# A change to a kernel

A Trainium2 kernel in Tile. Each change is traced through the code before it is run; then its result is given, and at the end why.

## The reference

~~~python
import jax, jax.numpy as jnp
from jax import lax
import numpy as np
D_MODEL = 1024
BATCH = 1
SEQ = 1024
DEPTH = 1
HEAD_DIM = 64
ATTN_HEADS = 8
ATTN_KV_HEADS = 2
ATTN_GROUP = ATTN_HEADS // ATTN_KV_HEADS
RET_HEADS = 8
ATTN_WIDTH = ATTN_HEADS * HEAD_DIM
KV_WIDTH = ATTN_KV_HEADS * HEAD_DIM
RET_WIDTH = RET_HEADS * HEAD_DIM
MIX_WIDTH = ATTN_WIDTH + RET_WIDTH
IN_PROJ = ATTN_WIDTH + 2 * KV_WIDTH + 4 * RET_WIDTH
WINDOW = 128
BLOCK = 128
RET_CHUNK = 128
ROPE_THETA = 10000.0
D_FF = -(-8 * D_MODEL // (3 * 256)) * 256
EPS = 1e-6
NEG_INF = -1e30
kernel_name = "hymba_swa_retention_encoder_block"
def rms_norm(x, w):
    xf = x.astype(jnp.float32)
    y = xf * lax.rsqrt(jnp.mean(xf * xf, axis=-1, keepdims=True) + EPS)
    return (y * w.astype(jnp.float32)).astype(x.dtype)
def rope(x, pos):
    d = x.shape[-1]
    inv_freq = ROPE_THETA ** (-jnp.arange(0, d, 2, dtype=jnp.float32) / d)
    ang = pos[:, None] * inv_freq[None, :]
    cos = jnp.concatenate([jnp.cos(ang), jnp.cos(ang)], -1)[None, :, None, :]
    sin = jnp.concatenate([jnp.sin(ang), jnp.sin(ang)], -1)[None, :, None, :]
    xf = x.astype(jnp.float32)
    x1, x2 = xf[..., : d // 2], xf[..., d // 2:]
    rot = jnp.concatenate([-x2, x1], axis=-1)
    return (xf * cos + rot * sin).astype(x.dtype)
def windowed_gqa_sink(q, k, v, sink):
    B, S, H, D = q.shape
    nb = S // BLOCK
    pad = ((0, 0), (BLOCK, BLOCK), (0, 0), (0, 0))
    kp = jnp.pad(k, pad).reshape(B, nb + 2, BLOCK, ATTN_KV_HEADS, D)
    vp = jnp.pad(v, pad).reshape(B, nb + 2, BLOCK, ATTN_KV_HEADS, D)
    kb = jnp.concatenate([kp[:, :-2], kp[:, 1:-1], kp[:, 2:]], axis=2)
    vb = jnp.concatenate([vp[:, :-2], vp[:, 1:-1], vp[:, 2:]], axis=2)
    qb = q.reshape(B, nb, BLOCK, ATTN_KV_HEADS, ATTN_GROUP, D)
    scale = D ** -0.5
    s = jnp.einsum('bnqkgd,bnjkd->bnkgqj', qb, kb).astype(jnp.float32) * scale
    q_pos = jnp.arange(nb)[:, None] * BLOCK + jnp.arange(BLOCK)[None, :]
    k_pos = jnp.arange(nb)[:, None] * BLOCK - BLOCK + jnp.arange(3 * BLOCK)[None, :]
    valid = (jnp.abs(q_pos[:, :, None] - k_pos[:, None, :]) <= WINDOW) \
        & (k_pos >= 0)[:, None, :] & (k_pos < S)[:, None, :]
    s = jnp.where(valid[None, :, None, None], s, NEG_INF)
    sink_l = sink.astype(jnp.float32).reshape(ATTN_KV_HEADS, ATTN_GROUP)[None, None, :, :, None, None]
    m = jnp.maximum(jnp.max(s, axis=-1, keepdims=True), sink_l)
    p = jnp.exp(s - m)
    p = p / (jnp.sum(p, axis=-1, keepdims=True) + jnp.exp(sink_l - m))
    o = jnp.einsum('bnkgqj,bnjkd->bnqkgd', p.astype(v.dtype), vb)
    return o.reshape(B, S, H * D)
def retention_direction(q, k, v, log_gamma, strict):
    B, H, S, D = q.shape
    C = RET_CHUNK
    nc = S // C
    qc = q.reshape(B, H, nc, C, D)
    kc = k.reshape(B, H, nc, C, D)
    vc = v.reshape(B, H, nc, C, D)
    idx = jnp.arange(C, dtype=jnp.float32)
    diff = idx[:, None] - idx[None, :]
    mask = diff > 0 if strict else diff >= 0
    lg = log_gamma[:, None, None]
    dmat = jnp.where(mask[None], jnp.exp(lg * jnp.maximum(diff, 0.0)[None]), 0.0)
    xi = jnp.exp(log_gamma[:, None] * (idx + 1.0)[None])
    zeta = jnp.exp(log_gamma[:, None] * (C - 1.0 - idx)[None])
    g_chunk = jnp.exp(log_gamma * C)[None, :, None, None]
    inner = jnp.einsum('bhcnd,bhcmd->bhcnm', qc, kc) * dmat[None, :, None]
    out_inner = jnp.einsum('bhcnm,bhcme->bhcne', inner, vc)
    kv = jnp.einsum('bhcmd,bhcme->bhcde', kc * zeta[None, :, None, :, None], vc)
    def step(r, kv_c):
        return g_chunk * r + kv_c, r
    _, states = lax.scan(step, jnp.zeros((B, H, D, D), jnp.float32), jnp.moveaxis(kv, 2, 0))
    states = jnp.moveaxis(states, 0, 2)
    cross = jnp.einsum('bhcnd,bhcde->bhcne', qc * xi[None, :, None, :, None], states)
    return (out_inner + cross).reshape(B, H, S, D)
def bidirectional_retention(q, k, v, log_fwd, log_bwd):
    fwd = retention_direction(q, k, v, log_fwd, False)
    bwd = retention_direction(jnp.flip(q, 2), jnp.flip(k, 2), jnp.flip(v, 2), log_bwd, True)
    return fwd + jnp.flip(bwd, 2)
def setup_inputs(seed: int = 0) -> dict:
    key = jax.random.key(seed)
    ks = jax.random.split(key, 16)
    f32 = jnp.float32
    nrm = lambda k, shape, fan_in: jax.random.normal(k, shape, f32) * fan_in ** -0.5
    base_decay = np.log(1.0 - 2.0 ** (-5.0 - np.arange(RET_HEADS))).astype(np.float32)
    base_decay = jnp.asarray(base_decay)[None, :]
    return {
        "x": jax.random.normal(ks[0], (BATCH, SEQ, D_MODEL), f32),
        "attn_norm_w": 1.0 + 0.02 * jax.random.normal(ks[1], (DEPTH, D_MODEL), f32),
        "w_in": nrm(ks[2], (DEPTH, D_MODEL, IN_PROJ), D_MODEL),
        "q_norm_w": 1.0 + 0.02 * jax.random.normal(ks[3], (DEPTH, HEAD_DIM), f32),
        "k_norm_w": 1.0 + 0.02 * jax.random.normal(ks[4], (DEPTH, HEAD_DIM), f32),
        "attn_sink": 0.5 * jax.random.normal(ks[5], (DEPTH, ATTN_HEADS), f32),
        "ret_log_decay_fwd": base_decay * (1.0 + 0.05 * jax.random.normal(ks[6], (DEPTH, RET_HEADS), f32)),
        "ret_log_decay_bwd": base_decay * (1.0 + 0.05 * jax.random.normal(ks[7], (DEPTH, RET_HEADS), f32)),
        "ret_norm_w": 1.0 + 0.02 * jax.random.normal(ks[8], (DEPTH, RET_WIDTH), f32),
        "w_out": nrm(ks[9], (DEPTH, MIX_WIDTH, D_MODEL), MIX_WIDTH),
        "ffn_norm_w": 1.0 + 0.02 * jax.random.normal(ks[10], (DEPTH, D_MODEL), f32),
        "w_gate": nrm(ks[11], (DEPTH, D_MODEL, D_FF), D_MODEL),
        "w_up": nrm(ks[12], (DEPTH, D_MODEL, D_FF), D_MODEL),
        "w_down": nrm(ks[13], (DEPTH, D_FF, D_MODEL), D_FF),
    }
def reference(x, attn_norm_w, w_in, q_norm_w, k_norm_w, attn_sink, ret_log_decay_fwd,
              ret_log_decay_bwd, ret_norm_w, w_out, ffn_norm_w, w_gate, w_up, w_down):
    B, S, _ = x.shape
    pos = jnp.arange(S, dtype=jnp.float32)
    split_at = np.cumsum([ATTN_WIDTH, KV_WIDTH, KV_WIDTH, RET_WIDTH, RET_WIDTH, RET_WIDTH]).tolist()
    h = x
    for l in range(DEPTH):
        n = rms_norm(h, attn_norm_w[l])
        proj = n @ w_in[l]
        aq, ak, av, rq, rk, rv, rg = jnp.split(proj, split_at, axis=-1)
        aq = rope(rms_norm(aq.reshape(B, S, ATTN_HEADS, HEAD_DIM), q_norm_w[l]), pos)
        ak = rope(rms_norm(ak.reshape(B, S, ATTN_KV_HEADS, HEAD_DIM), k_norm_w[l]), pos)
        av = av.reshape(B, S, ATTN_KV_HEADS, HEAD_DIM)
        y_attn = windowed_gqa_sink(aq, ak, av, attn_sink[l])
        rq = rope(rq.reshape(B, S, RET_HEADS, HEAD_DIM), pos)
        rk = rope(rk.reshape(B, S, RET_HEADS, HEAD_DIM), pos) * (HEAD_DIM ** -0.5)
        rv = rv.reshape(B, S, RET_HEADS, HEAD_DIM)
        to_bhsd = lambda t: jnp.transpose(t, (0, 2, 1, 3)).astype(jnp.float32)
        ret = bidirectional_retention(to_bhsd(rq), to_bhsd(rk), to_bhsd(rv),
                                      -jnp.abs(ret_log_decay_fwd[l].astype(jnp.float32)),
                                      -jnp.abs(ret_log_decay_bwd[l].astype(jnp.float32)))
        ret = jnp.transpose(ret, (0, 2, 1, 3)).astype(h.dtype)
        ret = rms_norm(ret, ret_norm_w[l].reshape(RET_HEADS, HEAD_DIM)).reshape(B, S, RET_WIDTH)
        y_ret = jax.nn.silu(rg) * ret
        h = h + jnp.concatenate([y_attn, y_ret], axis=-1) @ w_out[l]
        m = rms_norm(h, ffn_norm_w[l])
        h = h + (jax.nn.silu(m @ w_gate[l]) * (m @ w_up[l])) @ w_down[l]
    return h
_drawn_inputs = setup_inputs
def setup_inputs(seed=0):
    import zlib
    import numpy as np
    out = dict(_drawn_inputs(seed))
    spreads = {}
    factors = {'attn_norm_w': 2.84,
     'q_norm_w': 8.0,
     'k_norm_w': 8.0,
     'attn_sink': 8.0,
     'ret_norm_w': 6.842,
     'ffn_norm_w': 4.222}
    for name, (base, spread) in spreads.items():
        noise = np.random.default_rng([zlib.crc32(name.encode()), seed]).standard_normal(out[name].shape)
        drawn = base * np.exp(spread * noise) if base else spread * noise
        out[name] = __import__('jax').numpy.asarray(drawn.astype(out[name].dtype))
    for name, factor in factors.items():
        out[name] = (out[name] * factor).astype(out[name].dtype)
    return out
~~~

## The kernel

This version passes the check below. Parts that the changes do not touch are left out, as marked.

~~~python
from contextlib import ExitStack
import numpy as np
import concourse.bass as bass
import concourse.tile as tile
from concourse import mybir
from concourse._compat import with_exitstack
F32 = mybir.dt.float32
F32R = mybir.dt.float32r
AF = mybir.ActivationFunctionType
ALU = mybir.AluOpType
AX = mybir.AxisListType
PSUM = bass.MemoryType.PSUM
P = 128
S = 1024
DM = 1024
# ... lines 16 to 28 stand in the diff
SLOTS = {"kr": 8, "kv": 4, "y": 8, "t1": 2, "t2": 2, "t3": 2, "t4": 2, "t5": 2, "t6": 2, "t7": 3, "t8": 3, "t9": 2}
@with_exitstack
def hymba_block(ctx, tc, x, xT, cst, prm, retw, ffnw, wqkv, wkv, wout, wg, wu, wd, out):
    nc = tc.nc
    ahead = [AHEAD]
    class Engine:
        def __init__(self, eng):
            self.eng = eng
        def __getattr__(self, name):
            fn = getattr(self.eng, name)
            def issue(*args, **kw):
                if not ahead[0]:
                    return fn(*args, **kw)
                with tc.high_priority(ahead[0]):
# ... lines 43 to 48 stand in the diff
    st = ctx.enter_context(tc.tile_pool(name="st", bufs=3))
    pp = ctx.enter_context(tc.tile_pool(name="pp", bufs=1, space=PSUM))
    def f32(ap):
        return ap.bitcast(F32)
    def U(name, tag, dt=F32):
        return up.tile([P, 512], dt, name=name, tag=tag, bufs=SLOTS[tag])
    def mm_ps(name):
        return pp.tile([P, 512], F32, name=name, tag="mm", bufs=MM_BUFS)
    def ax_ps(name):
        return pp.tile([P, 512], F32, name=name, tag="ax", bufs=AX_BUFS)
    def bc(ap, pos, n):
        v = ap.unsqueeze(pos)
        shape = list(v.shape)
        shape[pos] = n
        return v.broadcast_to(shape)
    ident = const.tile([P, P], F32, name="ident")
    cosT = const.tile([P, NT, HD], F32, name="cosT")
    sinT = const.tile([P, NT, HD], F32, name="sinT")
# ... lines 67 to 71 left out
    retw_t = retw_dm[:, 0:512]
    mhalf = const.tile([P, 8], F32, name="mhalf")
    rstd = const.tile([P, 8], F32, name="rstd")
    rstd8 = const.tile([P, 8], F32, name="rstd8")
# ... lines 76 to 85 left out
    A, B, C, D, O = "a", "b", "c", "d", "o"
    src = {(A, 0): wqkv[0], (B, 0): wqkv[1], (A, 1): wqkv[2], (B, 1): wqkv[3], (C, 0): wkv, (D, 0): wqkv[4],
# ... lines 88 to 93 left out
    ffn_first = len(granules)
    for f in range(NF):
        granules += [w[f, i] for w in (wg, wu) for i in range(2)]
        if f % 2:
            granules += [wd[f - 1 + i // 2, i % 2] for i in range(4)]
    seq = []
    for c in chunks:
        n = WIDE if seq else 3
        seq += [(c, t, k) for k in range(8) for t in range(n)] + [(c, t, k) for t in range(n, NT) for k in range(8)]
    W = []
    pos = [0]
    freed = [0]
    hold = [False]
    begun = [0]
    taken = [0]
    banks, done, blocked = {}, set(), set()
    def load_next():
        was, ahead[0] = ahead[0], AHEAD_W
        i = len(W)
        raw = wp.tile([P, 512], F32, name=f"raw{i}", tag="raw", bufs=RAW_BUFS)
# ... lines 114 to 128 stand in the diff
        while n and len(W) < min(len(granules), freed[0] + W_BUFS):
            load_next()
            n -= 1
    def passes(ps, lh, ll, rh, rl, first, last):
        pe.matmul(ps, lh, rh, start=first, stop=False)
        pe.matmul(ps, lh, rl, start=False, stop=False)
        pe.matmul(ps, ll, rh, start=False, stop=last)
    def step():
        c, t, k = seq[pos[0]]
        pos[0] += 1
        per = 2 if c[0] == C else 1
        g = first_granule[c] + k // per
        while len(W) <= g:
            load_next()
        if c == chunks[0] and t == 0:
            split_x(k, 0)
# ... lines 145 to 149 left out
        hi, lo = W[g]
        ahead[0] = 0
        passes(banks[c, t][:, :width], X_hi[:, t, k, :], X_lo[:, t, k, :], hi[:, o:o + width], lo[:, o:o + width],
# ... lines 153 to 156 left out
        if k == 7:
            done.add((c, t))
        if t == NT - 1 and (k + 1) % per == 0:
            freed[0] = g + 1
        if not hold[0] and pos[0] % 2 == 0:
# ... lines 162 to 169 left out
    def fill(n):
        while n and can_step():
            step()
            n -= 1
# ... lines 174 to 181 left out
    def split_x(k, half):
# ... lines 183 to 188 left out
        act.activation(xh, xv, AF.Copy, scale=anw[:, k:k + 1])
        dve.scalar_tensor_tensor(xl, xv, anw[:, k:k + 1], f32(xh), op0=ALU.mult, op1=ALU.subtract)
    def row_rms(t):
# ... lines 192 to 196 left out
        act.activation(xv, xv, AF.Square, accum_out=ssq[:, c])
        dve.tensor_scalar(ssq[:, c], ssq[:, c], 1.0 / DM, EPS, op0=ALU.mult, op1=ALU.add)
        pool.tensor_tensor(rstd[:, c], ssq[:, c], mhalf[:, 0:1], op=ALU.pow)
        dve.tensor_scalar(rstd8[:, c], rstd[:, c], HD ** -0.5, None, op0=ALU.mult)
        dve.scalar_tensor_tensor(r2[:, c], rstd[:, c], 1.0 / HD, rstd[:, c], op0=ALU.mult, op1=ALU.mult)
# ... lines 202 to 206 left out
    hold[0] = True
    fill(24)
    hold[0] = False
# ... lines 210 to 212 left out
    nc.sync.dma_start(idx[:], cst[:, 1792:1796])
    nc.sync.dma_start(cosT[:].rearrange("p t d -> p (t d)"), cst[:, 0:512])
    nc.sync.dma_start(sinT[:].rearrange("p t d -> p (t d)"), cst[:, 512:1024])
    nc.sync.dma_start(ident[:], cst[:, 1408:1536])
    nc.sync.dma_start(retw_t, retw)
    qw, qws, kw, kws = (prmt[:, i * HD:(i + 1) * HD] for i in range(4))
    sink = prmt[:, 256:264]
    l3 = prmt[:, 264:280].rearrange("p (f h) -> p f h", f=2)
    dve.tensor_scalar(ld[:], l3, -1.0, None, op0=ALU.mult)
    dve.tensor_tensor(ld[:], ld[:], l3, op=ALU.min)
    for fb in range(2):
        dve.tensor_scalar(xi[:, :, fb], ld[:, fb, :], idx[:, fb:fb + 1], None, op0=ALU.mult)
        dve.tensor_scalar(ze[:, fb, :], ld[:, fb, :], idx[:, 2 + fb:3 + fb], None, op0=ALU.mult)
    act.activation(xi[:], xi[:], AF.Exp)
    act.activation(ze[:], ze[:], AF.Exp)
    act.activation(gall[:], ld[:], AF.Exp, scale=float(P))
# ... lines 229 to 235 stand in the diff
        a3 = in_v.rearrange("p (h d) -> p h d", d=HD)
        t3 = t2[:, :n].rearrange("p (h d) -> p h d", d=HD)
        if scale is None:
            dve.tensor_tensor(o3, a3, bc(ct, 1, nh), op=ALU.mult)
            sw = in_v.rearrange("p (h s d) -> p h s d", s=2, d=32)[:, :, ::-1, :]
            dve.tensor_tensor(t2[:, :n].rearrange("p (h s d) -> p h s d", s=2, d=32), sw,
                              bc(stb.rearrange("p (s d) -> p s d", s=2), 1, nh), op=ALU.mult)
        else:
            dve.scalar_tensor_tensor(o3, a3, scale, bc(ct, 1, nh), op0=ALU.mult, op1=ALU.mult)
# ... lines 245 to 253 stand in the diff
    dm = retw_dm[:, 512:1024]
    def decay_matrix(g):
        dv = dm.rearrange("p (h n) -> p h n", h=4)
        for h in range(4):
            hh = 4 * g + h
            dve.tensor_scalar(dv[:, h, :], ab[:, 0, :], ld[:, 0, hh:hh + 1], None, op0=ALU.mult)
            dve.scalar_tensor_tensor(dv[:, h, :], ab[:, 1, :], ld[:, 1, hh:hh + 1], dv[:, h, :], op0=ALU.mult, op1=ALU.add)
# ... lines 261 to 280 stand in the diff
            passes(pk[:, j * 256:j * 256 + 256], kh[:, j * P:j * P + P], kl[:, j * P:j * P + P],
                   vh[:, j * 256:j * 256 + 256], vl[:, j * 256:j * 256 + 256], True, True)
        yield
        pkv = pk[:].rearrange("p (j f q e) -> p j f q e", j=2, f=2, q=2)
        for fb in range(2):
            slot = t if fb == 0 else 7 - t
            if slot == 7:
# ... lines 288 to 305 stand in the diff
                if slot < 0:
                    for i in range(2):
# ... lines 308 to 323 stand in the diff
            pe.transpose(pt[:, 256 + j * P:256 + j * P + P], kr[:, j * P:j * P + P], ident[:])
# ... lines 325 to 331 stand in the diff
        bR = [half(2, i).rearrange("p (j q f e) -> p j q f e", j=2, q=2, f=2) for i in range(2)]
# ... lines 333 to 339 stand in the diff
            k0 = 256 + j * P
            f2 = lambda v: v[:, j].rearrange("p q n -> p (q n)")
# ... lines 342 to 354 stand in the diff
        yield
        psI = ax_ps(f"{n}i")
        for h in range(4):
            o = h * P
            pe.matmul(psI[:, o:o + P], sh[:, o:o + P], vhl[:, o:o + P], start=True, stop=False)
            pe.matmul(psI[:, o:o + P], sl[:, o:o + P], vhl[:, o:o + P], start=False, stop=True)
# ... lines 361 to 369 stand in the diff
        dve.tensor_reduce(ss[:], sq.rearrange("p (h e) -> p h e", h=4), AX.X, ALU.add)
# ... lines 371 to 378 stand in the diff
    def go(gen):
        next(gen, None)
    Y = [None] * NT
    BD = None
    old = iter(())
    for g in range(2):
        kvt = [U(f"KV{g}{i}", "kv") for i in range(4)]
        KV = lambda s: kvt[s // 2][:].rearrange("p (s f j e) -> p s f j e", s=2, f=2, j=2)[:, s % 2]
        krv = [U(f"krv{g}{t}", "kr") for t in range(NT)]
        prev = iter(())
        for t in range(NT):
            ps = need((A, g), t)
            gen = kv_phase(g, t, ps, krv[t][:, 0:256], krv[t][:, 256:512], KV)
            go(gen)
            took()
            if g == 0 and t + 3 < NT:
# ... lines 395 to 401 stand in the diff
                decay_matrix(g)
                act_table(AF.Silu)
            if g == 0 and t >= 4:
                if t == 4:
                    BD = up.tile([P, 4, DM], F32R, name="BD", tag="b16", bufs=1)
# ... lines 407 to 413 stand in the diff
        for c in range(NT):
            ps = need((B, g), c)
            if g == 0:
                Y[c] = U(f"Y{c}", "y")
            gen = ret_phase(g, c, ps, krv[c][:, 0:256], vhl, BD, Y[c][:, g * 256:g * 256 + 256])
# ... lines 419 to 435 stand in the diff
    ffnw_t = const.tile([P, DM], F32, name="ffnw_t", tag="c4")
    nc.sync.dma_start(ffnw_t[:], ffnw)
    K = up.tile([P, 4, S], F32R, name="K", tag="b16", bufs=1)
    V = [U(f"V{i}", "kv", F32R) for i in range(4)]
    vview = lambda t: V[t // 2][:].rearrange("p (t g i e) -> p t g i e", t=2, g=2, i=2)[:, t % 2]
    nsink = const.tile([P, 8], F32, name="nsink")
    def key_value(t, ps):
        n = f"k{t}"
        k32 = U(f"{n}k", "t1")
        sq = k32[:, 256:384]
        act.activation(sq, ps[:, 0:P], AF.Square)
        pv = ps[:, P:256].rearrange("p (g e) -> p g e", g=2)
        vv = vview(t)
        act.activation(vv[:, :, 0, :], pv, AF.Copy, scale=rstd[:, t:t + 1])
        a = st.tile([P, 8], F32, name=f"{n}a", tag="hsa")
        b = st.tile([P, 8], F32, name=f"{n}b", tag="hsb")
        kn = k32[:, P:256]
        dve.tensor_tensor(kn.rearrange("p (g d) -> p g d", g=2), ps[:, 0:P].rearrange("p (g d) -> p g d", g=2),
                          bc(kw, 1, 2), op=ALU.mult)
        dve.tensor_reduce(a[:, :2], sq.rearrange("p (h d) -> p h d", d=HD), AX.X, ALU.add)
        dve.tensor_scalar(a[:, :2], a[:, :2], r2[:, t:t + 1], EPS, op0=ALU.mult, op1=ALU.add)
        pool.tensor_tensor(b[:, :2], a[:, :2], mhalf[:, :2], op=ALU.pow)
        dve.scalar_tensor_tensor(vv[:, :, 1, :], pv, rstd[:, t:t + 1], f32(vv[:, :, 0, :]), op0=ALU.mult, op1=ALU.subtract)
        rope(k32[:, :P], kn, cosT[:, t, :], sinT[:, t, :], 2, n)
        kk = k32[:, 0:P].rearrange("p (g d) -> p g d", g=2)
        dve.scalar_tensor_tensor(kk, kk, rstd[:, t:t + 1], bc(b[:, :2], 2, HD), op0=ALU.mult, op1=ALU.mult)
        ks = U(f"{n}ks", "t2")
        ksv = ks[:].rearrange("p (g i r d) -> p g i r d", g=2, i=2, r=2)
        for g in range(2):
            act.activation(ksv[:, g, 0].bitcast(F32R), bc(kk[:, g], 1, 2), AF.Copy)
        yield
        for g in range(2):
            dve.tensor_tensor(ksv[:, g, 1], bc(kk[:, g], 1, 2), ksv[:, g, 0], op=ALU.subtract)
        pt = ax_ps(f"{n}pt")
        for i in range(4):
            pe.transpose(pt[:, i * P:i * P + P], ks[:, i * P:i * P + P], ident[:])
        act.copy(K[:, :, t * P:t * P + P], pt[:].rearrange("p (a n) -> p a n", a=4))
    def query(t, out):
        n = f"q{t}"
        ps = need((D, 0), t)
        q32 = U(f"{n}q", "t1")
        act.activation(q32[:], ps[:], AF.Square)
        yield
        a = st.tile([P, 8], F32, name=f"{n}a", tag="hsa")
        b = st.tile([P, 8], F32, name=f"{n}b", tag="hsb")
        dve.tensor_reduce(a[:], q32[:].rearrange("p (h d) -> p h d", d=HD), AX.X, ALU.add)
        dve.tensor_scalar(a[:], a[:], r2[:, t:t + 1], EPS, op0=ALU.mult, op1=ALU.add)
        add = rope(q32[:], ps[:], cosT[:, t, :], sinT[:, t, :], 8, n, add=False)
# ... lines 484 to 509 stand in the diff
        b0 = max(t - 1, 0)
        nb = min(t + 1, NT - 1) - b0 + 1
        nk = nb * P
        mo = (b0 - (t - 1)) * P
        hs = slice(4 * kv, 4 * kv + 4)
        nm, es, den = (st.tile([P, 4], F32, name=f"{n}{v}", tag=v) for v in ("nm", "es", "den"))
        pr = []
        for j in range(4):
            pss = ax_ps(f"{n}s{j}")
            for i in range(2):
                pe.matmul(pss[:, :nk], qT[kv][:, j * P:j * P + P], K[:, 2 * kv + i, b0 * P:b0 * P + nk],
                          start=i == 0, stop=i == 1)
            sm = U(f"{n}sm{j}", "kr")
            dve.tensor_tensor_reduce(sm[:, :nk], pss[:, :nk], mask[:, mo:mo + nk], 1.0, 3.0e38, ALU.add, ALU.min,
                                     accum_out=nm[:, j:j + 1])
            pr.append(sm)
        dve.tensor_tensor(nm[:], nm[:], nsink[:, hs], op=ALU.min)
        dve.tensor_tensor(es[:], nm[:], sink[:, hs], op=ALU.add)
        yield
        for j in range(4):
            act.activation(pr[j][:, :nk], pr[j][:, :nk], AF.Exp, bias=nm[:, j:j + 1], scale=-1.0,
                           accum_out=den[:, j:j + 1])
            if j == 0:
                act.activation(es[:], es[:], AF.Exp)
        yield
# ... lines 535 to 543 stand in the diff
            pt = ax_ps(f"{n}p{b}")
            for j in range(4):
# ... lines 546 to 570 stand in the diff
        for j in range(4):
# ... lines 572 to 578 stand in the diff
    prev = iter(())
    for t in range(NT):
        ps = need((C, 0), t)
        gen = key_value(t, ps)
        if t == 0:
            dve.tensor_scalar(nsink[:], sink, -1.0, None, op0=ALU.mult)
# ... lines 585 to 593 stand in the diff
    queries = [query(t, qTs[t]) for t in range(NT)]
    pool.tensor_tensor(cosT[:], cosT[:], bc(qw, 1, NT), op=ALU.mult)
    pool.tensor_tensor(sinT[:], sinT[:], bc(qws, 1, NT), op=ALU.mult)
# ... lines 597 to 603 stand in the diff
    yAs = {}
    def group(i):
        if i >= 2 * NT:
            return iter(())
        t, kv = divmod(i, 2)
        if kv == 0:
            yAs[t] = U(f"q{t}yA", "t6")
        return attend(t, kv, qTs[t], yAs[t])
    go(queries[0])
# ... lines 613 to 619 stand in the diff
    for i in range(2 * NT):
        t, kv = divmod(i, 2)
        q = queries[t + 2] if t + 2 < NT else iter(())
        nxt = group(i + 1)
        go(nxt)
        drain(old)
        go(cur)
        go(nxt)
        if kv == 0 and 0 < t and t + 1 < NT:
            go(queries[t + 1])
        go(q)
        go(nxt)
        go(q)
        if kv == 1 and t + 3 < NT:
            go(queries[t + 3])
        if i >= 8:
# ... lines 636 to 639 left out
    hold[0] = False
# ... lines 641 to 644 left out
    def residual(t, ch):
# ... lines 646 to 648 left out
        ps = need((O, ch), t)
        h = U(f"h{t}_{ch}", ("kr", "y")[ch])
        H[t][ch] = h
        dve.tensor_tensor(h[:], ps[:], xr[:], op=ALU.add)
        took()
        sq = U(f"hsq{t}_{ch}", "t9")
        act.activation(sq[:], h[:], AF.Square, accum_out=hss[:, t, ch:ch + 1])
    def norm_rows(t):
        dve.tensor_tensor(hr[:, t:t + 1], hss[:, t, 0:1], hss[:, t, 1:2], op=ALU.add)
        dve.tensor_scalar(hr[:, t:t + 1], hr[:, t:t + 1], 1.0 / DM, EPS, op0=ALU.mult, op1=ALU.add)
        pool.tensor_tensor(hr[:, t:t + 1], hr[:, t:t + 1], mhalf[:, 0:1], op=ALU.pow)
        hn = [U(f"hn{t}_{a}", ("t1", "t2")[a]) for a in range(2)]
        for a in range(2):
            dve.scalar_tensor_tensor(hn[a][:], H[t][a][:], hr[:, t:t + 1], ffnw_t[:, a * 512:a * 512 + 512],
                                     op0=ALU.mult, op1=ALU.mult)
        yield
        for a in range(2):
            pt = ax_ps(f"pm{t}_{a}")
            for j in range(4):
# ... lines 668 to 686 stand in the diff
    def weights(n):
        i = wpos[0]
        wpos[0] += n
        freed[0] = i
        while len(W) < i + n:
            load_next()
        return W[i:i + n]
    def gate_up(f):
        w4 = weights(4)
        for half in range(2):
            ts4 = slice(4 * half, 4 * half + 4)
            pg = mm_ps(f"pg{f}{half}")
            pu = mm_ps(f"pu{f}{half}")
            for ps, w in ((pg, w4[0:2]), (pu, w4[2:4])):
                for k in range(8):
                    wh, wl = w[k // 4]
                    c = slice((k % 4) * P, (k % 4) * P + P)
                    passes(ps[:], wh[:, c], wl[:, c], X_hi[:, ts4, k, :], X_lo[:, ts4, k, :], k == 0, k == 7)
                if f == 0 and half == 0 and ps is pg:
# ... lines 706 to 708 left out
            dve.tensor_tensor(a[:], a[:], pu[:], op=ALU.mult)
            tg = 4 * (f % 2) + 2 * half + 1
            ah, al = U(f"ah{f}{half}", f"t{tg}", F32R), U(f"al{f}{half}", f"t{tg + 1}", F32R)
            act.activation(ah[:], a[:], AF.Copy)
            dve.tensor_tensor(al[:], a[:], f32(ah[:]), op=ALU.subtract)
            AT[f, half] = ah, al
    def down(f0, w4, last):
        for t in range(NT):
            for ch in range(2):
                ps = ax_ps(f"pd{f0}{t}{ch}")
                for i in range(2):
                    ah, al = AT[f0 + i, t // 4]
                    c = slice((t % 4) * P, (t % 4) * P + P)
                    wh, wl = w4[2 * i + ch]
                    passes(ps[:], ah[:, c], al[:, c], wh[:], wl[:], i == 0, i == 1)
                h = H[t][ch]
                dve.tensor_tensor(h[:], h[:], ps[:], op=ALU.add)
# ... lines 726 to 735 stand in the diff
    inv = np.float32(10000.0) ** (-np.arange(0, HD, 2, dtype=np.float32) / np.float32(HD))
    ang = (pos[:, None] * inv[None, :]).astype(np.float32)
    c, s = np.cos(ang), np.sin(ang)
    cos = np.concatenate([c, c], -1).reshape(NT, P, HD).transpose(1, 0, 2).reshape(P, -1)
    sin = np.concatenate([-s, s], -1).reshape(NT, P, HD).transpose(1, 0, 2).reshape(P, -1)
    i = np.arange(P, dtype=np.float32)
    d = i[None, :] - i[:, None]
    mask = np.concatenate([np.where(d >= 0, 0.0, -NEG), np.zeros((P, P)), np.where(d <= 0, 0.0, -NEG)], 1)
    idx = np.stack([i + 1, P - i, P - 1 - i, i], 1)
    return [cos, sin, mask, np.eye(P), np.maximum(d, 0), np.maximum(-d, 0), idx]
def _layout(v):
    f = np.float32
    ktiles = lambda w: w.reshape(8, P, -1)
    w_in = v["w_in"][0]
    cols = lambda a, n: w_in[:, a:a + n]
    rq, rk, rv, rg = 768, 1280, 1792, 2304
# ... lines 752 to 760 left out
    att = wo[:512].reshape(2, 4, HD, DM).transpose(1, 0, 2, 3).reshape(512, DM)
    wo = np.concatenate([att, wo[512:]], 0)
    wout = np.stack([ktiles(wo[:, c * 512:c * 512 + 512]) for c in range(2)])
    ftile = lambda w: w.reshape(2, 4, P, NF, P).transpose(3, 0, 2, 1, 4).reshape(NF, 2, P, 512)
    swap = lambda w: np.concatenate([w[32:], w[:32]])
    qw, kw = v["q_norm_w"][0], v["k_norm_w"][0]
    rows = lambda a: np.broadcast_to(a[None, :], (P, a.shape[0]))
    prm = rows(np.concatenate([qw, swap(qw), kw, swap(kw), v["attn_sink"][0], v["ret_log_decay_fwd"][0],
                               v["ret_log_decay_bwd"][0]]))
    cst = np.concatenate([a.astype(f) for a in _constants()] + [v["attn_norm_w"][0].reshape(8, P).T], 1)
    return {"x": v["x"][0], "xT": v["x"][0].T.reshape(8, P, S), "cst": cst, "prm": prm,
            "retw": rows(v["ret_norm_w"][0]), "ffnw": rows(v["ffn_norm_w"][0]), "wqkv": wqkv, "wkv": wkv, "wout": wout,
            "wg": ftile(v["w_gate"][0]), "wu": ftile(v["w_up"][0]), "wd": v["w_down"][0].reshape(NF, P, 2, 512).transpose(0, 2, 1, 3)}
# ... lines 774 to 788 left out
~~~

## The check

Each version is built for the chip and then run in the instruction-level simulator with its race detector on. The run must end, and the outputs must be finite and agree with the reference within bounds. A version can fail by a data race, a semaphore race, a deadlock, NaN or inf, wrong values, a read of memory that it has not written, or a refusal by the build. The simulator fills memory that was never written with NaN and refuses most reads of bytes that still belong to an earlier tile. Tile gives a tile its slot at its first write; tiles of one tag take their slots in the order in which the code first writes them, while other ready work may be reordered; a deadlock over slots is found when the kernel is built. The race detector takes semaphore waits and drains, with what follows from them, as order. Queue order serves between TensorE's matmuls and transposes, except in the row-tile case below; on another engine it does not order a compute instruction's write after an earlier compute instruction's read, whatever the distance. It also counts as data races, when nothing orders them, two engines on one PSUM bank and 32-partition quadrant, reads included; two matmuls from different row tiles of one tiling mode into one bank and quadrant; and two Pool instructions in which different Q7 cores both read or both write the same 16 partitions, the cores being counted from each operand's start partition. A wait on an engine's compute instruction covers its earlier compute instructions. Most reads of SBUF or PSUM bytes last written under another tensor's name are refused, padding included.

## Change 1, to the kernel above

~~~diff
--- before.py
+++ after.py
@@ -16,13 +16,23 @@
 NT = S // P
 HD = 64
 NF = 22
+NF_RUN = 22
 EPS = 1e-6
 NEG = -1e30
 W_BUFS = 10
 RAW_BUFS = 4
 MM_BUFS = 3
 AX_BUFS = 5
-FILL_A = 5
+W_FIRST = ("pp", "dd") * 4
+W_MID = "ap"
+W_HOLD = "pp"
+W_FFN = "pp"
+ENG = {"a_rope": "d", "r_rope": "d", "a_vz": "d", "a_kh": "a", "a_vh": "a", "a_kl": "d", "a_vl": "d", "a_kv": "a", "scan": "d",
+       "r_vh": "a", "r_Rh": "a", "r_Rl": "p", "r_vl": "p", "r_gw": "p", "r_qkh": "a", "r_bqh": "a", "r_bql": "a",
+       "r_sh": "a", "r_sl": "d", "r_y": "d", "r_sq": "a", "r_yn": "d", "r_yg": "p", "q_rope": "p", "q_n": "d", "q_h": "a",
+       "q_l": "p", "q_T": "a", "p_n": "pppp", "p_h": "a", "o_c": "a", "o_h": "a", "o_l": "p", "y_h": "a", "m_h": "a"}
+FILL = {"A": 5, "Aend": 3, "B1": 2, "B2": 3, "B3": 2, "B4": 1, "C1": 5, "C2": 3, "D0": 4, "D1": 2, "T1": 1, "T2": 1, "T3": 1,
+        "O0": 8, "O1": 4, "O2": 4}
 AHEAD = 0
 AHEAD_W = 0
 WIDE = 1
@@ -43,6 +53,21 @@
                     return fn(*args, **kw)
             return issue
     pe, act, dve, pool = (Engine(e) for e in (nc.tensor, nc.scalar, nc.vector, nc.gpsimd))
+    def on(op):
+        return {"a": act, "d": dve, "p": pool}[ENG[op]]
+    def copy(op, out, in_):
+        eng = on(op)
+        if eng is act:
+            act.activation(out, in_, AF.Copy)
+        elif eng is dve:
+            dve.tensor_copy(out, in_)
+        else:
+            pool.tensor_scalar(out, in_, 1.0, 1.0, op0=ALU.mult, op1=ALU.mult)
+    def square(op, out, in_):
+        if on(op) is act:
+            act.activation(out, in_, AF.Square)
+        else:
+            on(op).tensor_tensor(out, in_, in_, op=ALU.mult)
     const = ctx.enter_context(tc.tile_pool(name="const", bufs=1))
     wp = ctx.enter_context(tc.tile_pool(name="wp", bufs=1))
     up = ctx.enter_context(tc.tile_pool(name="up", bufs=1))
@@ -114,15 +139,15 @@
         hi = wp.tile([P, 512], F32R, name=f"wh{i}", tag="wh", bufs=W_BUFS)
         lo = wp.tile([P, 512], F32R, name=f"wl{i}", tag="wl", bufs=W_BUFS)
         nc.sync.dma_start(raw[:], granules[i])
-        if i < 8 and i % 2:
+        mode = W_FIRST[i] if i < 8 else W_FFN if i >= ffn_first else W_HOLD if hold[0] else W_MID
+        e1, e2 = mode
+        if e1 == "a":
+            act.copy(hi[:], raw[:])
+        elif e1 == "d":
             dve.tensor_copy(hi[:], raw[:])
-            dve.tensor_tensor(lo[:], raw[:], f32(hi[:]), op=ALU.subtract)
-        elif 8 <= i < ffn_first and not hold[0]:
-            act.copy(hi[:], raw[:])
-            pool.tensor_tensor(lo[:], raw[:], f32(hi[:]), op=ALU.subtract)
         else:
             pool.tensor_scalar(hi[:], raw[:], 1.0, 1.0, op0=ALU.mult, op1=ALU.mult)
-            pool.tensor_tensor(lo[:], raw[:], f32(hi[:]), op=ALU.subtract)
+        (dve if e2 == "d" else pool).tensor_tensor(lo[:], raw[:], f32(hi[:]), op=ALU.subtract)
         W.append((hi, lo))
         ahead[0] = was
     def pump(n):
@@ -229,7 +254,7 @@
     g4 = gall[:].rearrange("p f (j two) -> p f j two", two=2)
     for par in range(2):
         dve.tensor_copy(gt[par * 64:par * 64 + 64], g4[par * 64:par * 64 + 64, :, :, par])
-    def rope(outv, in_v, ct, stb, nh, name, scale=None, add=True):
+    def rope(outv, in_v, ct, stb, nh, name, scale=None, add=None):
         t2 = U(f"{name}_t2", "t9")
         n = nh * HD
         o3 = outv.rearrange("p (h d) -> p h d", d=HD)
@@ -245,9 +270,9 @@
             for d0, d1 in ((0, 32), (32, 0)):
                 dve.scalar_tensor_tensor(t3[:, :, d0:d0 + 32], a3[:, :, d1:d1 + 32], scale,
                                          bc(stb[:, d0:d0 + 32], 1, nh), op0=ALU.mult, op1=ALU.mult)
-        finish = lambda eng: eng.tensor_tensor(outv, outv, t2[:, :n], op=ALU.add)
+        finish = lambda op: on(op).tensor_tensor(outv, outv, t2[:, :n], op=ALU.add)
         if add:
-            finish(dve)
+            finish(add)
         return finish
     ab = const.tile([P, 2, P], F32, name="ab")
     nc.sync.dma_start(ab[:].rearrange("p a n -> p (a n)"), cst[:, 1536:1792])
@@ -261,20 +286,20 @@
         act.activation(dm, dm, AF.Exp)
     def kv_phase(g, t, ps, kr, rv, KV):
         n = f"a{g}{t}"
-        rope(kr, ps[:, 0:256], cosT[:, t, :], sinT[:, t, :], 4, n, rstd8[:, t:t + 1])
+        rope(kr, ps[:, 0:256], cosT[:, t, :], sinT[:, t, :], 4, n, rstd8[:, t:t + 1], "a_rope")
         act.activation(rv, ps[:, 256:512], AF.Copy, scale=rstd[:, t:t + 1])
         vz = U(f"{n}vz", "t6")
         vzv = vz[:].rearrange("p (j f q e) -> p j f q e", j=2, f=2, q=2)
         v4 = rv.rearrange("p (j q e) -> p j q e", j=2, q=2)
         for fb in range(2):
             z = ze[:, fb, 4 * g:4 * g + 4].rearrange("p (j q) -> p j q", j=2)
-            dve.tensor_tensor(vzv[:, :, fb], v4, bc(z, 3, HD), op=ALU.mult)
+            on("a_vz").tensor_tensor(vzv[:, :, fb], v4, bc(z, 3, HD), op=ALU.mult)
         kh, kl = U(f"{n}kh", "t3", F32R), U(f"{n}kl", "t4", F32R)
-        act.activation(kh[:, :256], kr, AF.Copy)
+        copy("a_kh", kh[:, :256], kr)
         vh, vl = U(f"{n}vh", "t1", F32R), U(f"{n}vl", "t2", F32R)
-        act.activation(vh[:], vz[:], AF.Copy)
-        dve.tensor_tensor(kl[:, :256], kr, f32(kh[:, :256]), op=ALU.subtract)
-        dve.tensor_tensor(vl[:], vz[:], f32(vh[:]), op=ALU.subtract)
+        copy("a_vh", vh[:], vz[:])
+        on("a_kl").tensor_tensor(kl[:, :256], kr, f32(kh[:, :256]), op=ALU.subtract)
+        on("a_vl").tensor_tensor(vl[:], vz[:], f32(vh[:]), op=ALU.subtract)
         yield
         pk = ax_ps(f"{n}pk")
         for j in range(2):
@@ -288,18 +313,18 @@
                 continue
             for par in range(2):
                 rows = slice(par * 64, par * 64 + 64)
-                act.copy(KV(slot)[rows, fb], pkv[rows, :, fb, par, :])
+                copy("a_kv", KV(slot)[rows, fb], pkv[rows, :, fb, par, :])
     def kv_scan(g, KV):
         gg = bc(gt[:, :, 2 * g:2 * g + 2], 3, HD)
         for s in range(1, 7):
             tmp = st.tile([P, 2, 2, HD], F32, name=f"sc{g}{s}", tag="sc", bufs=1)
-            dve.tensor_tensor(tmp[:], KV(s - 1), gg, op=ALU.mult)
-            dve.tensor_tensor(KV(s), KV(s), tmp[:], op=ALU.add)
+            on("scan").tensor_tensor(tmp[:], KV(s - 1), gg, op=ALU.mult)
+            on("scan").tensor_tensor(KV(s), KV(s), tmp[:], op=ALU.add)
     def states(g, c, KV, BD, rv, vhl):
         bR = [BD[:, 2 + c % 2, i * 512:i * 512 + 512].rearrange("p (j q f e) -> p j q f e", j=2, q=2, f=2) for i in range(2)]
         vv = vhl[:].rearrange("p (h i e) -> p h i e", h=4, i=2)
         v4 = rv.rearrange("p (h e) -> p h e", h=4)
-        act.activation(vv[:, :, 0, :], v4, AF.Copy)
+        copy("r_vh", vv[:, :, 0, :], v4)
         for par in range(2):
             rows = slice(par * 64, par * 64 + 64)
             for fb, slot in ((0, c - 1), (1, 6 - c)):
@@ -308,16 +333,16 @@
                         pool.memset(f32(bR[i][rows, :, par, fb, :]), 0.0)
                     continue
                 r = KV(slot)[rows, fb]
-                act.copy(bR[0][rows, :, par, fb, :], r)
-                pool.tensor_tensor(bR[1][rows, :, par, fb, :], r, f32(bR[0][rows, :, par, fb, :]), op=ALU.subtract)
-        pool.tensor_tensor(vv[:, :, 1, :], v4, f32(vv[:, :, 0, :]), op=ALU.subtract)
+                copy("r_Rh", bR[0][rows, :, par, fb, :], r)
+                on("r_Rl").tensor_tensor(bR[1][rows, :, par, fb, :], r, f32(bR[0][rows, :, par, fb, :]), op=ALU.subtract)
+        on("r_vl").tensor_tensor(vv[:, :, 1, :], v4, f32(vv[:, :, 0, :]), op=ALU.subtract)
     def ret_phase(g, c, ps, kr, vhl, BD, yv):
         n = f"r{g}{c}"
         qr = U(f"{n}qr", "t1")
-        rope(qr[:, :256], ps[:, 0:256], cosT[:, c, :], sinT[:, c, :], 4, n, rstd[:, c:c + 1])
+        rope(qr[:, :256], ps[:, 0:256], cosT[:, c, :], sinT[:, c, :], 4, n, rstd[:, c:c + 1], "r_rope")
         gw = qr[:, 256:512]
         act.activation(gw, ps[:, 256:512], AF.Silu, scale=rstd[:, c:c + 1])
-        pool.tensor_tensor(gw, gw, retw_t[:, g * 256:g * 256 + 256], op=ALU.mult)
+        on("r_gw").tensor_tensor(gw, gw, retw_t[:, g * 256:g * 256 + 256], op=ALU.mult)
         yield
         pt = ax_ps(f"{n}pt")
         for j in range(2):
@@ -325,7 +350,7 @@
         for j in range(2):
             pe.transpose(pt[:, j * P:j * P + P], qr[:, j * P:j * P + P], ident[:])
         qkh, qkl = U(f"{n}qkh", "t2", F32R), U(f"{n}qkl", "t3", F32R)
-        act.copy(qkh[:], pt[:])
+        copy("r_qkh", qkh[:], pt[:])
         dve.tensor_tensor(qkl[:], pt[:], f32(qkh[:]), op=ALU.subtract)
         half = lambda a, i: BD[:, a + c % 2, i * 512:i * 512 + 512]
         bq = [half(0, i).rearrange("p (j q n) -> p j q n", j=2, q=2) for i in range(2)]
@@ -333,7 +358,7 @@
         for i, qk in ((0, qkh), (1, qkl)):
             for par in range(2):
                 rows = slice(par * 64, par * 64 + 64)
-                act.copy(bq[i][rows, :, par, :], f32(qk[rows, 0:256]).rearrange("p (j n) -> p j n", j=2))
+                copy("r_bq" + "hl"[i], bq[i][rows, :, par, :], f32(qk[rows, 0:256]).rearrange("p (j n) -> p j n", j=2))
         yield
         psS = ax_ps(f"{n}s")
         for j in range(2):
@@ -342,13 +367,13 @@
             passes(psS[:, j * 256:j * 256 + 256], qkh[:, k0:k0 + P], qkl[:, k0:k0 + P], f2(bq[0]), f2(bq[1]), True, True)
         sd, sh, sl = U(f"{n}sd", "t6"), U(f"{n}sh", "t7", F32R), U(f"{n}sl", "t8", F32R)
         dve.tensor_tensor(sd[:], psS[:], dm, op=ALU.mult)
-        act.copy(sh[:], sd[:])
+        copy("r_sh", sh[:], sd[:])
         psC = ax_ps(f"{n}c")
         for j in range(2):
             f3 = lambda v: v[:, j].rearrange("p q f e -> p (q f e)")
             passes(psC[:, j * 256:j * 256 + 256], qkh[:, j * P:j * P + P], qkl[:, j * P:j * P + P], f3(bR[0]), f3(bR[1]),
                    True, True)
-        dve.tensor_tensor(sl[:], sd[:], f32(sh[:]), op=ALU.subtract)
+        on("r_sl").tensor_tensor(sl[:], sd[:], f32(sh[:]), op=ALU.subtract)
         cx = U(f"{n}cx", "t5")
         cv = cx[:].rearrange("p (h f e) -> p h f e", h=4, f=2)
         dve.tensor_tensor(cv, psC[:].rearrange("p (h f e) -> p h f e", h=4, f=2), bc(xi[:, 4 * g:4 * g + 4, :], 3, HD), op=ALU.mult)
@@ -361,9 +386,9 @@
         yield
         dve.tensor_tensor(cx[:], cx[:], psI[:], op=ALU.add)
         y4 = yv.rearrange("p (h e) -> p h e", h=4)
-        dve.tensor_tensor(y4, cv[:, :, 0, :], cv[:, :, 1, :], op=ALU.add)
+        on("r_y").tensor_tensor(y4, cv[:, :, 0, :], cv[:, :, 1, :], op=ALU.add)
         sq = cx[:, 0:256]
-        act.activation(sq, yv, AF.Square)
+        square("r_sq", sq, yv)
         ss = st.tile([P, 4], F32, name=f"{n}ss", tag="ss")
         rn = st.tile([P, 4], F32, name=f"{n}rn", tag="rn")
         yield
@@ -371,8 +396,8 @@
         dve.tensor_scalar(ss[:], ss[:], 1.0 / HD, EPS, op0=ALU.mult, op1=ALU.add)
         pool.tensor_tensor(rn[:], ss[:], mhalf[:, :4], op=ALU.pow)
         yield
-        dve.tensor_tensor(y4, y4, bc(rn[:], 2, HD), op=ALU.mult)
-        pool.tensor_tensor(yv, yv, gw, op=ALU.mult)
+        on("r_yn").tensor_tensor(y4, y4, bc(rn[:], 2, HD), op=ALU.mult)
+        on("r_yg").tensor_tensor(yv, yv, gw, op=ALU.mult)
     def drain(gen):
         for _ in gen:
             pass
@@ -395,7 +420,7 @@
                 row_rms(t + 3)
             go(old)
             drain(prev)
-            fill(FILL_A)
+            fill(FILL["A"])
             go(gen)
             drain(old)
             if t == 2:
@@ -407,7 +432,7 @@
                 pool.memset(f32(BD[:, t - 4, :]), 0.0)
             prev = gen
         drain(prev)
-        fill(3)
+        fill(FILL["Aend"])
         kv_scan(g, KV)
         vhl = U(f"vhl{g}0", "t4", F32R)
         states(g, 0, KV, BD, krv[0][:, 256:512], vhl)
@@ -419,17 +444,17 @@
             go(gen)
             took()
             go(old)
-            fill(2)
+            fill(FILL["B1"])
             go(gen)
             drain(old)
-            fill(3)
+            fill(FILL["B2"])
             go(gen)
             if c + 1 < NT:
                 vhl = U(f"vhl{g}{c + 1}", "t4", F32R)
                 states(g, c + 1, KV, BD, krv[c + 1][:, 256:512], vhl)
-            fill(2)
+            fill(FILL["B3"])
             go(gen)
-            fill(1)
+            fill(FILL["B4"])
             go(gen)
             old = gen
     nc.sync.dma_start(mask[:], cst[:, 1024:1408])
@@ -484,26 +509,26 @@
         took()
         yield
         pool.tensor_tensor(b[:], a[:], mhalf[:], op=ALU.pow)
-        add(pool)
+        add("q_rope")
         yield
         dve.tensor_scalar(b[:], b[:], rstd8[:, t:t + 1], -1.0, op0=ALU.mult, op1=ALU.mult)
         q3 = q32[:].rearrange("p (h d) -> p h d", d=HD)
-        dve.tensor_tensor(q3, q3, bc(b[:], 2, HD), op=ALU.mult)
+        on("q_n").tensor_tensor(q3, q3, bc(b[:], 2, HD), op=ALU.mult)
         qs = [U(f"{n}qs{i}", ("t2", "t3")[i]) for i in range(2)]
         qv = [q[:].rearrange("p (h i d) -> p h i d", h=4, i=2) for q in qs]
         qa = [q32[:, i * 256:i * 256 + 256].rearrange("p (h d) -> p h d", h=4) for i in range(2)]
         for i in range(2):
-            act.activation(qv[i][:, :, 0, :].bitcast(F32R), qa[i], AF.Copy)
+            copy("q_h", qv[i][:, :, 0, :].bitcast(F32R), qa[i])
         yield
         for i in range(2):
-            pool.tensor_tensor(qv[i][:, :, 1, :], qa[i], qv[i][:, :, 0, :], op=ALU.subtract)
+            on("q_l").tensor_tensor(qv[i][:, :, 1, :], qa[i], qv[i][:, :, 0, :], op=ALU.subtract)
         yield
         for i in range(2):
             pt = ax_ps(f"{n}pt{i}")
             for h in range(4):
                 pe.transpose(pt[:, h * P:h * P + P], qs[i][:, h * P:h * P + P], ident[:])
             qt = U(f"{n}qT{i}", ("t4", "t5")[i], F32R)
-            act.copy(qt[:], pt[:])
+            copy("q_T", qt[:], pt[:])
             out.append(qt)
     def attend(t, kv, qT, yA):
         n = f"q{t}{kv}"
@@ -535,9 +560,13 @@
         dve.tensor_tensor(den[:], den[:], es[:], op=ALU.add)
         dve.reciprocal(den[:], den[:])
         for j in range(4):
-            pool.tensor_scalar(pr[j][:, :nk], pr[j][:, :nk], den[:, j:j + 1], 1.0, op0=ALU.mult, op1=ALU.mult)
-        yield
-        fill(1)
+            eng = {"a": act, "d": dve, "p": pool}[ENG["p_n"][j]]
+            if eng is act:
+                act.activation(pr[j][:, :nk], pr[j][:, :nk], AF.Copy, scale=den[:, j:j + 1])
+            else:
+                eng.tensor_scalar(pr[j][:, :nk], pr[j][:, :nk], den[:, j:j + 1], 1.0, op0=ALU.mult, op1=ALU.mult)
+        yield
+        fill(FILL["T1"])
         po = ax_ps(f"{n}o")
         ph, pl = [], []
         for b in range(nb):
@@ -546,25 +575,25 @@
                 pe.transpose(pt[:, j * P:j * P + P], pr[j][:, b * P:b * P + P], ident[:])
             ph.append(U(f"{n}ph{b}", "t7", F32R))
             pl.append(U(f"{n}pl{b}", "t8", F32R))
-            act.copy(ph[b][:], pt[:])
+            copy("p_h", ph[b][:], pt[:])
             dve.tensor_tensor(pl[b][:], pt[:], f32(ph[b][:]), op=ALU.subtract)
-        fill(1)
+        fill(FILL["T2"])
         for b in range(nb):
             vv = vview(b0 + b)[:, kv].rearrange("p i e -> p (i e)")
             pe.matmul(po[:], vv, ph[b][:], start=b == 0, stop=False)
             pe.matmul(po[:], vv, pl[b][:], start=False, stop=b == nb - 1)
             if b:
-                fill(1)
+                fill(FILL["T3"])
         yield
         own = slice(kv * HD, kv * HD + HD)
         other = slice(HD - kv * HD, P - kv * HD)
-        act.copy(yA[own, :], po[other, :])
+        copy("o_c", yA[own, :], po[other, :])
         dve.tensor_tensor(yA[own, :], yA[own, :], po[own, :], op=ALU.add)
         if kv:
             yh = X_hi[:, t, 0:4, :].rearrange("p j n -> p (j n)")
             yl = X_lo[:, t, 0:4, :].rearrange("p j n -> p (j n)")
-            act.activation(yh, yA[:], AF.Copy)
-            pool.tensor_tensor(yl, yA[:], f32(yh), op=ALU.subtract)
+            copy("o_h", yh, yA[:])
+            on("o_l").tensor_tensor(yl, yA[:], f32(yh), op=ALU.subtract)
             blocked.discard((O, t, 0))
     def ret_rows(t):
         pt = ax_ps(f"py{t}")
@@ -572,7 +601,7 @@
             pe.transpose(pt[:, j * P:j * P + P], Y[t][:, j * P:j * P + P], ident[:])
         yh = X_hi[:, t, 4:8, :].rearrange("p j n -> p (j n)")
         yl = X_lo[:, t, 4:8, :].rearrange("p j n -> p (j n)")
-        act.copy(yh, pt[:])
+        copy("y_h", yh, pt[:])
         dve.tensor_tensor(yl, pt[:], f32(yh), op=ALU.subtract)
         blocked.discard((O, t, 1))
     blocked.update((O, t, i) for t in range(NT) for i in range(2))
@@ -585,9 +614,9 @@
         go(gen)
         took()
         drain(old)
-        fill(5)
+        fill(FILL["C1"])
         drain(prev)
-        fill(3)
+        fill(FILL["C2"])
         prev = gen
     act_table(AF.Exp)
     qTs = [[] for _ in range(NT)]
@@ -597,7 +626,7 @@
     for t in range(2):
         for _ in range(5):
             go(queries[t])
-        fill(4)
+        fill(FILL["D0"])
         if t == 0:
             drain(prev)
     hold[0] = True
@@ -613,7 +642,7 @@
     cur = group(0)
     for _ in range(3):
         go(cur)
-        fill(2)
+        fill(FILL["D1"])
     go(queries[1])
     go(queries[2])
     old = iter(())
@@ -668,19 +697,19 @@
                 pe.transpose(pt[:, j * P:j * P + P], hn[a][:, j * P:j * P + P], ident[:])
             mh = X_hi[:, t, 4 * a:4 * a + 4, :].rearrange("p j n -> p (j n)")
             ml = X_lo[:, t, 4 * a:4 * a + 4, :].rearrange("p j n -> p (j n)")
-            act.copy(mh, pt[:])
+            copy("m_h", mh, pt[:])
             dve.tensor_tensor(ml, pt[:], f32(mh), op=ALU.subtract)
     for t in range(NT):
         residual(t, 0)
-        fill(8)
+        fill(FILL["O0"])
     prev = iter(())
     for t in range(NT):
         residual(t, 1)
         gen = norm_rows(t)
         go(gen)
-        fill(4)
+        fill(FILL["O1"])
         drain(prev)
-        fill(4)
+        fill(FILL["O2"])
         prev = gen
     AT = {}
     wpos = [ffn_first]
@@ -726,10 +755,10 @@
                 if last:
                     nc.sync.dma_start(out[t * P:(t + 1) * P, ch * 512:ch * 512 + 512], h[:])
     ahead[0] = 0
-    for f in range(0, NF, 2):
+    for f in range(0, NF_RUN, 2):
         gate_up(f)
         gate_up(f + 1)
-        down(f, weights(4), f + 2 == NF)
+        down(f, weights(4), f + 2 == NF_RUN)
 _NAMES = ["x", "xT", "cst", "prm", "retw", "ffnw", "wqkv", "wkv", "wout", "wg", "wu", "wd"]
 def _constants():
     pos = np.arange(S, dtype=np.float32)
~~~

### Trace

1. Hunks in order.
- Constants: `FILL_A` goes; `NF_RUN`, `W_FIRST`, `W_MID`, `W_HOLD`, `W_FFN`, `ENG`, `FILL` arrive.
- Helpers `on`, `copy`, `square` are added.
- `load_next`: engine choice for tags "wh"/"wl" now comes from a mode string.
- `rope`: default `add=True` becomes `add=None`; `finish` takes an op name; tag "t9" is involved.
- `kv_phase`, `kv_scan`, `states`, `ret_phase`: engines come from the table (t1 to t8, "kr", "kv", BD, PSUM "ax" reads).
- Main loops: fill counts come from `FILL`.
- `query`, `attend`, `ret_rows`, `norm_rows`: engines come from the table.
- Final loop: `NF` becomes `NF_RUN`.
No tag, bufs, shape or tile is added.

2. Weight modes. `mode = W_FIRST[i] if i < 8 else W_FFN if i >= ffn_first else W_HOLD if hold[0] else W_MID`.
- i=0: "pp", so Pool scales and Pool subtracts; the old else branch did the same.
- i=1 and i=7: "dd", as in the old `i < 8 and i % 2`.
- A middle granule with hold off: "ap", act.copy then Pool, as before. With hold on: "pp", as before.
- i at or above `ffn_first`: "pp", as before.
`W_FIRST` has 8 entries, so index 7 is the last one used. `e1, e2 = mode` unpacks a two-character string. Identical streams result.

3. `copy` with "a" issues `act.activation(out, in_, AF.Copy)` where several sites had `act.copy`. Is that a new operand form? `act.activation(vv[:, :, 0, :], v4, AF.Copy)` already used a 4-byte strided output, and `act.activation(rv, ps[:, 256:512], AF.Copy, ...)` already read PSUM. The Trainium skill's ScalarE page lists copy among that engine's operations, and the cheap functions such as copy are stated to be in every table set. An added table load is therefore not forced, and values stay `in`. The comparison `eng is act` works because `on` returns the same `Engine` objects.

4. Does any table entry put Pool on PSUM, which the Trainium skill's PSUM page forbids? Entries with "p":
- `r_Rl`: SBUF KV and BD.
- `r_vl`: krv and vhl, SBUF.
- `r_gw`: gw and retw_t, SBUF.
- `r_yg`: yv and gw, SBUF.
- `q_rope`: q32 and t2, SBUF.
- `q_l`: qa and qv, SBUF.
- `p_n`: pr, SBUF.
- `o_l`: yA and X_hi, SBUF.
PSUM readers routed through the table are `a_kv`, `r_qkh`, `q_T`, `p_h`, `o_c`, `y_h`, `m_h`, all "a". None reaches Pool.

5. Engines against the old lines. `a_vz` d, `a_kh` a, `a_vh` a, `a_kl` d, `a_vl` d, `scan` d, `r_vh` a, `r_Rh` a, `r_sh` a, `r_sl` d, `r_y` d, `r_sq` a with `AF.Square`, `r_yn` d, `q_n` d, `q_h` a, `o_h` a: each equals the removed line's engine. `"r_bq" + "hl"[i]` yields `r_bqh` and `r_bql`, both present and both "a". No key is missing, so no KeyError at build.

6. Fill counts: A 5 (old `FILL_A` 5), Aend 3, B1 to B4 2, 3, 2, 1, C1 5, C2 3, D0 4, D1 2, T1 to T3 1 each, O0 8, O1 4, O2 4. Each equals its removed literal. First-write order of "mm" and "ax" tiles is therefore unmoved.

7. Final loop: `range(0, NF_RUN, 2)` runs f = 0 to 20. `f + 2 == NF_RUN` holds at f=20, so `last` is true once and the output stores are issued. All 22 FFN tiles run.

8. `rope`'s default changes, so every caller must be listed.
- `kv_phase` passes `rstd8[:, t:t + 1], "a_rope"` positionally as scale and add: `finish("a_rope")` runs on DVE.
- `ret_phase` passes `rstd[:, c:c + 1], "r_rope"`: DVE.
- `query` passes `add=False`, keeps the returned lambda, and later calls `add("q_rope")`: Pool, as the old `add(pool)`.
- `key_value` is outside every hunk: `rope(k32[:, :P], kn, cosT[:, t, :], sinT[:, t, :], 2, n)`.
Does the last still get its add?

9. In `key_value`, scale is None and add now takes its default None. The None-scale branch writes `dve.tensor_tensor(o3, a3, bc(ct, 1, nh), op=ALU.mult)`, so k32[:, 0:128] = kn * cos, and writes t2[:, :128] = swapped kn * sin. Then `if add:` sees None and skips `finish`. Before, True led to `finish(dve)`, which did outv + t2. The call's return value is discarded, so nothing else can add t2. For t=0, 3 and 7 alike, k32 stays at the cosine half.

10. Does any later line fold t2 in? The next lines are `kk = k32[:, 0:P]...`, then `dve.scalar_tensor_tensor(kk, kk, rstd[:, t:t + 1], bc(b[:, :2], 2, HD), ...)`, then the splits into `ksv` and the transposes into K. None names t2. So K holds k * cos instead of k * cos + rot(k) * sin.

11. How large is the error? At position 1 the first frequency has angle 1, so sin is about 0.84 against cos 0.54; over 1024 positions the sine term is as large as the cosine one for the fast frequencies. `q_norm_w` and `k_norm_w` are both scaled by 8, so logits have a spread of tens and the softmax is sharp; altered logits pick other keys. The attention half of the mix, hence h and the output, moves far beyond rounding.

12. Could this fail earlier in another way? The t2 tile in "t9" is written and never read in `key_value`; its two slots are released after its DVE writers, and Tile orders the next tile's writer behind them. Nothing waits on a missing reader, so no deadlock follows. k32[:, 0:128] is fully written by o3 before it is read, so no NaN fill is touched. Logits remain finite and `nm` takes the minimum with `nsink`, which bounds the exponent, so no inf appears.

13. The lines of `rope` between the branches and `finish` are shown in the diff, and the call in `key_value` is printed, so nothing left out decides this. Ranking: the lost sine term of the key rotation is certain on every schedule; no race, refusal or hang was found in the table routing. The forecast is a run that ends with finite outputs disagreeing with the reference.

Verdict before the run: it gives wrong values (chance of passing: 3 in 100).

### Result

The version gave wrong values.

~~~text
output 0 (1, 1024, 1024): relative error 3.181e-01 (under 2e-2 is asked for); farthest at (0, 163, 263): -18.124378204345703 for 9.742402076721191
~~~

## Trying a fix

Steps 8 to 10 of the trace found this fault: `key_value` is the one caller left on the new default `add=None`. The relative error 3.181e-01, against 2e-2, with -18.12 for 9.74 at (0, 163, 263), fits keys without their sine term. The call must name an add on `dve`.

~~~diff
--- before.py
+++ after.py
@@ -28,5 +28,5 @@
 W_HOLD = "pp"
 W_FFN = "pp"
-ENG = {"a_rope": "d", "r_rope": "d", "a_vz": "d", "a_kh": "a", "a_vh": "a", "a_kl": "d", "a_vl": "d", "a_kv": "a", "scan": "d",
+ENG = {"a_rope": "d", "r_rope": "d", "k_rope": "d", "a_vz": "d", "a_kh": "a", "a_vh": "a", "a_kl": "d", "a_vl": "d", "a_kv": "a", "scan": "d",
        "r_vh": "a", "r_Rh": "a", "r_Rl": "p", "r_vl": "p", "r_gw": "p", "r_qkh": "a", "r_bqh": "a", "r_bql": "a",
        "r_sh": "a", "r_sl": "d", "r_y": "d", "r_sq": "a", "r_yn": "d", "r_yg": "p", "q_rope": "p", "q_n": "d", "q_h": "a",
@@ -482,5 +482,5 @@
         pool.tensor_tensor(b[:, :2], a[:, :2], mhalf[:, :2], op=ALU.pow)
         dve.scalar_tensor_tensor(vv[:, :, 1, :], pv, rstd[:, t:t + 1], f32(vv[:, :, 0, :]), op0=ALU.mult, op1=ALU.subtract)
-        rope(k32[:, :P], kn, cosT[:, t, :], sinT[:, t, :], 2, n)
+        rope(k32[:, :P], kn, cosT[:, t, :], sinT[:, t, :], 2, n, add="k_rope")
         kk = k32[:, 0:P].rearrange("p (g d) -> p g d", g=2)
         dve.scalar_tensor_tensor(kk, kk, rstd[:, t:t + 1], bc(b[:, :2], 2, HD), op0=ALU.mult, op1=ALU.mult)
~~~

The new key `k_rope` maps to `dve`, so `finish` again adds t2 into k32 before `kk` is scaled, as in the passing kernel. The other printed callers name their add or pass False. Engines, fill counts and slots then equal the old ones; only `act.copy` written as `act.activation` with `AF.Copy` differs, which leaves little risk of a second fault. Chance of passing: 95 in 100.

The patched version passed the check.

The run confirms that the outputs agree once `key_value` names its addition; the patched version was not run on a chip. The patch cures the fault: the addition runs on `dve` at its former place, with no further order. It gives up no part of the change, since `add=None` stays and the engine is chosen through `ENG`. The other entries of the table ran only with the engines printed; other choices for them remain untested. No other printed call needs mending.

## Why change 1 failed

The deciding rule comes from the code: the reference's `rope` returns `xf * cos + rot * sin` for keys as for queries, and the helper makes that sum only in `finish`. In the first kernel the default `add=True` protected the call in `key_value`, which names no `add`. A chip would be harmed too, since the program itself lacks the addition (not run).

The trace in hindsight. The forecast was right. Step 9 decided it, by pairing the new default with the unedited call in `key_value`, and step 10 closed the escape by finding no later reader of `t2`. The statement in step 11 that logits have a spread of tens is an estimate, not a measured figure; the first result confirms only that the error is large. That run also ended with finite outputs, as step 12 argued. It does not separately test the engine routing of steps 2 to 5, but the patched version keeps that routing and passed.

To carry over. When a refactor changes a parameter's default in a helper such as `rope`, list every call that omits the argument, those outside the diff included, and check that the skipped work is done elsewhere.
